# A change to a kernel

A Trainium2 kernel in Tile. Each change is traced through the code before it is run; then its result is given, and at the end why.

## The inputs

From the reference program:

~~~python
D_MODEL = 2048
BATCH = 1
SEQ = 512
DEPTH = 1
CHUNK = 64
D_MIX = D_MODEL
D_HGRN = D_MIX // 2
HGRN_HEAD_DIM = 128
HGRN_HEADS = D_HGRN // HGRN_HEAD_DIM
D_SSM = D_MIX - D_HGRN
SSM_HEAD_DIM = 64
SSM_HEADS = D_SSM // SSM_HEAD_DIM
SSM_GROUPS = 4
SSM_HPG = SSM_HEADS // SSM_GROUPS
SSM_STATE = 128
SSM_CONV = 4
SSM_CONV_DIM = D_SSM + 2 * SSM_GROUPS * SSM_STATE
D_IN_PROJ = 4 * D_HGRN + D_SSM + SSM_CONV_DIM + SSM_HEADS
D_FF = 5632
FFN_CONV = 3
N_MOD = 6
EPS = 1e-6
DT_MIN = 1e-3
DT_MAX = 1e-1
A_MIN = 1.0
A_MAX = 16.0
kernel_name = 'hybrid_hgrn2_ssd_convffn_adaln'
_first_inputs = setup_inputs
_narrow_inputs = setup_inputs
~~~

The reference program's inputs, by name, type and shape:

~~~text
x: float32 [1, 512, 2048]
c: float32 [1, 2048]
w_mod: float32 [1, 2048, 12288]
b_mod: float32 [1, 12288]
norm1_w: float32 [1, 2048]
w_in: float32 [1, 2048, 7184]
hgrn_lb: float32 [2, 1024]
hgrn_gnorm_w: float32 [1, 1024]
ssd_conv_w: float32 [1, 4, 2048]
ssd_conv_b: float32 [1, 2048]
ssd_dt_bias: float32 [1, 16]
ssd_a_log: float32 [1, 16]
ssd_d: float32 [1, 16]
ssd_norm_w: float32 [1, 1024]
w_out: float32 [1, 2048, 2048]
norm2_w: float32 [1, 2048]
ffn_w_up: float32 [1, 2048, 11264]
ffn_conv_w: float32 [1, 3, 11264]
ffn_conv_b: float32 [1, 11264]
ffn_w_down: float32 [1, 5632, 2048]
final_norm_w: float32 [2048]
~~~

## The kernel

This version passes the check below. Parts that the changes do not touch are left out, as marked.

~~~python
from contextlib import ExitStack
import concourse.bass as bass
from concourse import mybir
from concourse._compat import with_exitstack
from concourse.masks import make_identity
F32 = mybir.dt.float32
F32R = mybir.dt.float32r
I8 = mybir.dt.int8
AF = mybir.ActivationFunctionType
ALU = mybir.AluOpType
PSUM = bass.MemoryType.PSUM
P = 128
S = 512
NT = S // P
D = 2048
KT = D // P
DH = 1024
HEADS = 8
GROUPS = 4
HPG = 4
HD = 64
DFF = 5632
NF = DFF // P
EPS = 1e-6
C_Q, C_F, C_V, C_G, C_Z, C_X, C_B, C_C, C_DT = 0, 1024, 2048, 3072, 4096, 5120, 6144, 6656, 7168
SEGMENTS = ((0, 0, 2), (1, 0, 2), (2, 0, 4), (1, 2, 6), (0, 2, 8), (2, 4, 10), (1, 6, 12), (0, 8, 16), (2, 10, 16),
            (1, 12, 16))
LEVELS = (1, 2, 4, 8, 16, 32, 64)
@with_exitstack
def hybrid_block_kernel(
    ctx: ExitStack,
    tc,
    x, c, w_mod, b_mod, norm1_w, w_in, hgrn_lb, hgrn_gnorm_w, ssd_conv_w, ssd_conv_b,
    ssd_dt_bias, ssd_a_log, ssd_d, ssd_norm_w, w_out, norm2_w, ffn_w_up, ffn_conv_w,
    ffn_conv_b, ffn_w_down, final_norm_w, out,
):
# ... lines 37 to 40 left out
    cst = ctx.enter_context(tc.tile_pool(name="cst", bufs=1))
    big = ctx.enter_context(tc.tile_pool(name="big", bufs=15))
    wst = ctx.enter_context(tc.tile_pool(name="wst", bufs=6))
    modp = ctx.enter_context(tc.tile_pool(name="modp", bufs=2))
    tmp = ctx.enter_context(tc.tile_pool(name="tmp", bufs=10))
    sml = ctx.enter_context(tc.tile_pool(name="sml", bufs=3))
    psa = ctx.enter_context(tc.tile_pool(name="psa", bufs=6, space=PSUM))
    psm = ctx.enter_context(tc.tile_pool(name="psm", bufs=2, space=PSUM))
    uid = [0]
    def nm(s):
        uid[0] += 1
        return f"{s}_{uid[0]}"
    def E(dtype=F32, name="e", tag="e"):
        return big.tile([P, 2048], dtype, tag=tag, name=nm(name), bufs={"e": 12, "y": 2, "a": 2}[tag])
    def T(name="t", dtype=F32):
        return tmp.tile([P, 512], dtype, tag="t", name=nm(name))
    def ACC(name="acc"):
        return psa.tile([P, 512], F32, tag="acc", name=nm(name))
    def MIS(name="mis"):
        return psm.tile([P, 512], F32, tag="mis", name=nm(name))
    def SM(cols, name="s"):
        return sml.tile([P, cols], F32, tag=f"s{cols}", name=nm(name))
    def CT(shape, name, dtype=F32):
        return cst.tile(shape, dtype, tag=name, name=name)
    V, A, G, PE = nc.vector, nc.scalar, nc.gpsimd, nc.tensor
    def bc(ap, shape):
        return ap.unsqueeze(len(ap.shape)).broadcast_to(shape)
    ident = CT([P, P], "ident")
    make_identity(nc, ident)
    ones = CT([P, P], "ones")
    V.memset(ones, 1.0)
    tri = CT([P, P], "tri")
    G.affine_select(out=tri, in_=ones, pattern=[[1, P]], base=0, channel_multiplier=-1,
                    compare_op=ALU.is_ge, fill=0.0)
    tri64 = CT([P, P], "tri64")
    V.tensor_copy(out=tri64, in_=tri)
    V.memset(tri64[0:64, 64:128], 0.0)
    suf = CT([P, P], "suf")
    G.affine_select(out=suf, in_=ones, pattern=[[-1, P]], base=-1, channel_multiplier=1,
                    compare_op=ALU.is_ge, fill=0.0)
    l1m = CT([P, P], "l1m")
    V.memset(l1m, 0.0)
    V.tensor_copy(out=l1m[0:64, 0:64], in_=suf[0:64, 0:64])
    V.tensor_scalar(out=l1m[64:128, 64:128], in0=tri[64:128, 64:128], scalar1=-1.0, scalar2=None, op0=ALU.mult)
    expo = CT([P, 32], "expo")
    V.memset(expo, -0.5)
    lmask = {}
    one8 = tmp.tile([P, 256], I8, tag="t", name="one8")
    V.memset(one8, 1)
    for h in LEVELS:
        nb = P // (2 * h)
        m = CT([P, 256], f"lm{h}", I8)
        G.affine_select(out=m, in_=one8, pattern=[[0, 4], [-2 * h, nb], [0, h]], base=0,
                        channel_multiplier=1, compare_op=ALU.is_ge, fill=0.0)
        G.affine_select(out=m, in_=m, pattern=[[0, 4], [2 * h, nb], [0, h]], base=h - 1,
                        channel_multiplier=-1, compare_op=ALU.is_ge, fill=0.0)
        lmask[h] = m
    def vec_t(parts, name, q=nc.gpsimd):
        rows = T(name + "r")
        n = sum(k for _, k in parts)
        r = 0
        for ap, k in parts:
            q.dma_start(out=rows[r:r + k, 0:P], in_=ap)
            r += k
        ps = MIS()
        PE.transpose(out=ps[:, 0:n], in_=rows[0:n, 0:P], identity=ident[0:n, 0:n])
        t = CT([P, n], name)
        V.tensor_copy(out=t, in_=ps[:, 0:n])
        return t
    def r1(ap):
        return ap.rearrange("o (r p) -> (o r) p", p=P)
    def r2(ap):
        return ap.rearrange("o w (r p) -> (o w r) p", p=P)
    cT = vec_t([(r1(c), KT)], "cT", nc.sync)
    csig = SM(KT)
    A.activation(out=csig, in_=cT, func=AF.Sigmoid)
    V.tensor_tensor(out=cT, in0=cT, in1=csig, op=ALU.mult)
    def wchunk(dram, k0, nk, pieces):
        raw = wst.tile([P, 2, 512], F32, tag="raw", name=nm("raw"))
        hi = wst.tile([P, 2, 512], F32R, tag="hi", name=nm("whi"), bufs=2)
        lo = wst.tile([P, 2, 512], F32R, tag="lo", name=nm("wlo"), bufs=2)
        o = w = 0
        parts = []
        for c0, n in pieces:
            nc.sync.dma_start(
                out=raw[:, 0:nk, o:o + n],
                in_=dram[k0 * P:(k0 + nk) * P, c0:c0 + n].rearrange("(k p) n -> p k n", p=P))
            if n < P:
                shp = [P, nk, P // n, n]
                parts.append((hi[:, 0:nk, o:o + P].rearrange("p k (r n) -> p k r n", n=n),
                              lo[:, 0:nk, o:o + P].rearrange("p k (r n) -> p k r n", n=n),
                              raw[:, 0:nk, o:o + n].unsqueeze(2).broadcast_to(shp)))
            else:
                w = o + n
            o += n
        if w:
            parts.insert(0, (hi[:, 0:nk, 0:w], lo[:, 0:nk, 0:w], raw[:, 0:nk, 0:w]))
        with tc.high_priority(offset=600):
            for h_, l_, r_ in parts:
                A.copy(out=h_, in_=r_)
                V.tensor_tensor(out=l_, in0=r_, in1=h_.bitcast(F32), op=ALU.subtract)
        return hi, lo
    def mm3(ps, lh, ll, rh, rl, first, last):
        PE.matmul(out=ps, lhsT=lh, rhs=rh, start=first, stop=False)
        PE.matmul(out=ps, lhsT=lh, rhs=rl, start=False, stop=False)
        PE.matmul(out=ps, lhsT=ll, rhs=rh, start=False, stop=last)
    modT = CT([P, 64], "modT")
    MCOL = {0: 0, 1: 16, 3: 32, 4: 48}
    def mod_unit(part, j2):
        u = part * 8 + j2
        acc = modp.tile([P, 512], F32, tag="macc", name=nm("macc"))[:, 0:256]
        for q in range(4):
            m = wst.tile([P, 4, 256], F32, tag="raw", name=nm("m"))
            nc.sync.dma_start(out=m, in_=wmod[q * 512:(q + 1) * 512, u * 256:(u + 1) * 256].rearrange(
                "(k p) n -> p k n", p=P))
            for k in range(4):
                kt = 4 * q + k
                if kt == 0:
                    V.tensor_scalar(out=acc, in0=m[:, k, :], scalar1=cT[:, kt:kt + 1], scalar2=None, op0=ALU.mult)
                else:
                    V.scalar_tensor_tensor(out=acc, in0=m[:, k, :], scalar=cT[:, kt:kt + 1], in1=acc,
                                           op0=ALU.mult, op1=ALU.add)
            if q < 3:
                yield
        ps = MIS()
        if part in (2, 5):
            PE.matmul(out=ps[:, 0:256], lhsT=ones, rhs=acc, start=True, stop=True)
            g = gates[part][:, j2 * 256:(j2 + 1) * 256]
            V.tensor_tensor(out=g, in0=g, in1=ps[:, 0:256], op=ALU.add)
        else:
            for i in range(2):
                PE.matmul(out=ps[:, i:i + 1], lhsT=acc[:, i * P:(i + 1) * P], rhs=ones[:, 0:1], start=True, stop=True)
            k = 2 * j2
            o = MCOL[part] + k
            V.tensor_tensor(out=modT[:, o:o + 2], in0=ps[:, 0:2], in1=bT[:, part * 16 + k:part * 16 + k + 2],
                            op=ALU.add)
            if part == 4:
                V.scalar_tensor_tensor(out=modT[:, o:o + 2], in0=modT[:, o:o + 2], scalar=1.0, in1=n2T[:, k:k + 2],
                                       op0=ALU.add, op1=ALU.mult)
        yield
    bg = []
    rate, credit = [0], [0]
    def tick(n=None):
        credit[0] += rate[0] if n is None else n
        while credit[0] >= 1:
            credit[0] -= 1
            while bg:
                if next(bg[0], "end") == "end":
                    bg.pop(0)
                else:
                    break
    def mod_pair(j2):
        acc = modp.tile([P, 512], F32, tag="macc", name=nm("macc"))
        for q in range(8):
            m = wst.tile([P, 2, 512], F32, tag="raw", name=nm("m"))
# ... lines 196 to 199 left out
            for k in range(2):
                kt = 2 * q + k
                if kt == 0:
                    V.tensor_scalar(out=acc, in0=m[:, k, :], scalar1=cT[:, kt:kt + 1], scalar2=None, op0=ALU.mult)
                else:
                    V.scalar_tensor_tensor(out=acc, in0=m[:, k, :], scalar=cT[:, kt:kt + 1], in1=acc,
                                           op0=ALU.mult, op1=ALU.add)
            yield
        with tc.high_priority(offset=3000):
            ps = MIS()
            for i in range(4):
                PE.matmul(out=ps[:, i:i + 1], lhsT=acc[:, i * P:(i + 1) * P], rhs=ones[:, 0:1], start=True, stop=True)
            k = 2 * j2
            V.tensor_tensor(out=modT[:, 16 + k:18 + k], in0=ps[:, 0:2], in1=bT[:, 16 + k:18 + k], op=ALU.add)
            V.scalar_tensor_tensor(out=modT[:, 16 + k:18 + k], in0=modT[:, 16 + k:18 + k], scalar=1.0,
                                   in1=n1T[:, k:k + 2], op0=ALU.add, op1=ALU.mult)
            V.tensor_tensor(out=modT[:, k:k + 2], in0=ps[:, 2:4], in1=bT[:, k:k + 2], op=ALU.add)
            make_h1(k)
            make_h1(k + 1)
    gates = {}
    def gate_tile(part):
        g = E(name="gate", tag="a")
        nc.scalar.dma_start(out=g, in_=b_mod[0, part * D:(part + 1) * D].partition_broadcast(P))
        gates[part] = g
    def mod_row(part, j2):
        acc = mod_acc(part * 8 + j2)
        ps = MIS()
        PE.matmul(out=ps[:, 0:256], lhsT=ones, rhs=acc, start=True, stop=True)
        g = gates[part][:, j2 * 256:(j2 + 1) * 256]
        V.tensor_tensor(out=g, in0=g, in1=ps[:, 0:256], op=ALU.add)
    def rstd_of(ssq, n, width):
        ms = SM(n, "ms")
        V.tensor_scalar(out=ms, in0=ssq, scalar1=1.0 / width, scalar2=EPS, op0=ALU.mult, op1=ALU.add)
        r = SM(n, "rstd")
        G.tensor_tensor(out=r, in0=ms, in1=expo[:, 0:n], op=ALU.pow)
        return r
    def rstd_bcast(rs):
        ps = MIS()
        for t in range(NT):
            PE.matmul(out=ps[:, t * P:(t + 1) * P], lhsT=rs[:, t:t + 1].broadcast_to([P, P]), rhs=ident,
                      start=True, stop=True)
        b = T("rstdb")
        A.copy(out=b, in_=ps)
        return b
    def transposed_one(src, dst, k0, t, evac, n=4):
        ps = MIS()
        for j in range(n):
            PE.transpose(out=ps[:, j * P:(j + 1) * P], in_=src[:, (k0 + j) * P:(k0 + j + 1) * P], identity=ident)
        o = dst.rearrange("p (j s) -> p j s", j=4)[:, k0 % 4:k0 % 4 + n, t * P:(t + 1) * P]
        i = ps[:, 0:n * P].rearrange("p (j s) -> p j s", j=n)
        if evac % 2:
            A.copy(out=o, in_=i)
        else:
            V.tensor_copy(out=o, in_=i)
    def modulate(src, kt, rb, a, sh, hi, lo):
        t = T("hm")
        V.scalar_tensor_tensor(out=t, in0=src, scalar=a, in1=rb, op0=ALU.mult, op1=ALU.mult)
        A.activation(out=hi, in_=t, func=AF.Identity, bias=sh)
        V.scalar_tensor_tensor(out=lo, in0=t, scalar=sh, in1=hi.bitcast(F32), op0=ALU.add, op1=ALU.subtract)
    xs_ = [E(name="x") for _ in range(NT)]
    xT = [E(name="xT", tag="a" if q == 3 else "e") for q in range(4)]
    def x_load(t):
        nc.sync.dma_start(out=xs_[t], in_=xd[t * P:(t + 1) * P, :])
    def x_norm(t):
        sq = SM(1, "sq")
        A.activation(out=xbc[t].rearrange("p b s -> p (b s)"), in_=xs_[t], func=AF.Square, accum_out=sq)
        r = rstd_of(sq, 1, D)
        V.tensor_scalar(out=xs_[t], in0=xs_[t], scalar1=r, scalar2=None, op0=ALU.mult)
        for q in range(4):
            transposed_one(xs_[t], xT[q], 4 * q, t, 1)
    p1 = vec_t([(r1(b_mod), 96), (r1(norm1_w), 16), (r1(norm2_w), 16)], "p1")
    bT, n1T, n2T = p1[:, 0:96], p1[:, 96:112], p1[:, 112:128]
    p2 = vec_t([(r1(hgrn_gnorm_w), 8), (r1(ssd_norm_w), 8), (r2(ssd_conv_w), 64), (r1(ssd_conv_b), 16),
                (hgrn_lb.rearrange("l (r p) -> (l r) p", p=P), 16)], "p2")
    gnT, snT, cwT, cbT = p2[:, 0:8], p2[:, 8:16], p2[:, 16:80], p2[:, 80:96]
    lb0, lb1 = p2[:, 96:104], p2[:, 104:112]
    lmx = SM(8)
    V.tensor_tensor(out=lmx, in0=lb0, in1=lb1, op=ALU.max)
    lbT, omlT = CT([P, 8], "lbT"), CT([P, 8], "omlT")
    le0, le1 = SM(8), SM(8)
    V.tensor_tensor(out=le0, in0=lb0, in1=lmx, op=ALU.subtract)
    V.tensor_tensor(out=le1, in0=lb1, in1=lmx, op=ALU.subtract)
    A.activation(out=le0, in_=le0, func=AF.Exp)
    A.activation(out=le1, in_=le1, func=AF.Exp)
    V.tensor_tensor(out=le1, in0=le1, in1=le0, op=ALU.add)
    V.reciprocal(out=le1, in_=le1)
    V.tensor_tensor(out=lbT, in0=le0, in1=le1, op=ALU.mult)
    V.tensor_scalar(out=omlT, in0=lbT, scalar1=-1.0, scalar2=1.0, op0=ALU.mult, op1=ALU.add)
    dtb = CT([16, 1], "dtb")
    nc.gpsimd.dma_start(out=dtb, in_=ssd_dt_bias.rearrange("o h -> h o"))
    an = CT([16, 1], "an")
    nc.gpsimd.dma_start(out=an, in_=ssd_a_log.rearrange("o h -> h o"))
    A.activation(out=an, in_=an, func=AF.Exp)
    V.tensor_scalar(out=an, in0=an, scalar1=-1.0, scalar2=None, op0=ALU.mult)
    dskip = CT([P, 16], "dskip")
    nc.gpsimd.dma_start(out=dskip, in_=ssd_d[0].partition_broadcast(P))
    hhi = [None] * KT
    hlo = [None] * KT
    htiles = {}
    def h_slot(kt):
        q, j = divmod(kt, 4)
        if j == 0:
            htiles[q] = (E(F32R, "hhi"), E(F32R, "hlo"))
        hi, lo = htiles[q]
        hhi[kt], hlo[kt] = hi[:, j * 512:(j + 1) * 512], lo[:, j * 512:(j + 1) * 512]
    def make_h1(kt):
        h_slot(kt)
        t = T("hm")
        src = xT[kt // 4][:, (kt % 4) * 512:(kt % 4 + 1) * 512]
        A.activation(out=t, in_=src, func=AF.Identity, scale=modT[:, 16 + kt:17 + kt], bias=modT[:, kt:kt + 1])
        A.copy(out=hhi[kt], in_=t)
        V.tensor_tensor(out=hlo[kt], in0=t, in1=hhi[kt].bitcast(F32), op=ALU.subtract)
    def make_h2(kt, src, rb):
        h_slot(kt)
        modulate(src, kt, rb, modT[:, 48 + kt:49 + kt], modT[:, 32 + kt:33 + kt], hhi[kt], hlo[kt])
    ytile = []
    def yv(t):
        return ytile[t // 2].rearrange("p (t f) -> p t f", t=2)[:, t % 2, :]
    xbc = {}
    def ssd_block(ps, g, which):
        ch = {0: 2 * g, 1: 2 * g + 1, 2: 8 + g, 3: 12 + g}[which]
        y = T("cy")
        A.activation(out=y, in_=ps, func=AF.Identity, scale=cwT[:, 48 + ch:49 + ch], bias=cbT[:, ch:ch + 1])
        for k in (1, 2, 3):
            V.scalar_tensor_tensor(out=y[:, k:], in0=ps[:, :S - k], scalar=cwT[:, (3 - k) * 16 + ch:(3 - k) * 16 + ch + 1],
                                   in1=y[:, k:], op0=ALU.mult, op1=ALU.add)
        sg = T("csg")
        A.activation(out=sg, in_=y, func=AF.Sigmoid)
        V.tensor_tensor(out=xbc[g][:, which, :], in0=y, in1=sg, op=ALU.mult)
    drm = ctx.enter_context(tc.tile_pool(name="drm", bufs=1, space=bass.MemoryType.DRAM))
    acrow = drm.tile([64, P], F32, tag="acrow", name="acrow")
    dtt = CT([P, 64], "dtt")
    dta = CT([P, 64], "dta")
    negb = CT([P, 16, 4, 2], "negb")
    e3 = CT([P, 3, 64], "e3")
    def ssd_dt(ps):
        n = 16
        xb, r, e, z, z2, p = (T(s) for s in ("xb", "re", "en", "zz", "z2", "pp"))
        xb, r, e, z, z2, p = (t[0:n, :] for t in (xb, r, e, z, z2, p))
        A.activation(out=xb, in_=ps[0:n, :], func=AF.Identity, bias=dtb)
        V.scalar_tensor_tensor(out=e, in0=xb, scalar=-1.0, in1=xb, op0=ALU.mult, op1=ALU.min)
        A.activation(out=e, in_=e, func=AF.Exp)
        V.tensor_scalar(out=z, in0=e, scalar1=2.0, scalar2=None, op0=ALU.add)
        V.reciprocal(out=z, in_=z)
        V.tensor_tensor(out=z, in0=z, in1=e, op=ALU.mult)
        V.tensor_tensor(out=z2, in0=z, in1=z, op=ALU.mult)
        V.tensor_scalar(out=p, in0=z2, scalar1=1.0 / 19, scalar2=None, op0=ALU.mult)
        for k in (17, 15, 13, 11, 9, 7, 5, 3):
            V.scalar_tensor_tensor(out=p, in0=p, scalar=1.0 / k, in1=z2, op0=ALU.add, op1=ALU.mult)
        V.scalar_tensor_tensor(out=p, in0=p, scalar=1.0, in1=z, op0=ALU.add, op1=ALU.mult)
        V.tensor_scalar(out=r, in0=xb, scalar1=0.0, scalar2=None, op0=ALU.max)
        V.scalar_tensor_tensor(out=r, in0=p, scalar=2.0, in1=r, op0=ALU.mult, op1=ALU.add)
        V.tensor_scalar(out=xb, in0=r, scalar1=an, scalar2=None, op0=ALU.mult)
        pt = MIS()
        for t in range(NT):
            PE.transpose(out=pt[:, t * 16:(t + 1) * 16], in_=r[:, t * P:(t + 1) * P], identity=ident[0:16, 0:16])
            PE.transpose(out=pt[:, 64 + t * 16:64 + (t + 1) * 16], in_=xb[:, t * P:(t + 1) * P], identity=ident[0:16, 0:16])
        V.tensor_copy(out=dtt, in_=pt[:, 0:64])
        V.tensor_copy(out=dta, in_=pt[:, 64:128])
        pc = MIS()
        for i, m in enumerate((tri, suf, ones, tri64, l1m)):
            PE.matmul(out=pc[:, i * 64:(i + 1) * 64], lhsT=m, rhs=dta, start=True, stop=True)
        A.activation(out=e3.rearrange("p a b -> p (a b)"), in_=pc[:, 0:192], func=AF.Exp)
        V.tensor_scalar(out=negb[:, :, :, 0].rearrange("p h c -> p c h"),
                        in0=pc[:, 192:256].rearrange("p (c h) -> p c h", h=16),
                        scalar1=-1.0, scalar2=None, op0=ALU.mult)
        V.tensor_copy(out=negb[:, :, :, 1].rearrange("p h c -> p c h"),
                      in_=pc[:, 256:320].rearrange("p (c h) -> p c h", h=16))
        pr = MIS()
        PE.matmul(out=pr[0:64, 0:P], lhsT=dta, rhs=tri64, start=True, stop=True)
        ar = T("acr")
        V.tensor_copy(out=ar[0:64, 0:P], in_=pr[0:64, 0:P])
        nc.gpsimd.dma_start(out=acrow, in_=ar[0:64, 0:P])
    def ssd_mix(g):
        xb = xbc[g]
        eac = e3[:, 0, :].rearrange("p (c h) -> p c h", h=16)
        dec = e3[:, 1, :].rearrange("p (c h) -> p c h", h=16)
        cdb = e3[:, 2, :].rearrange("p (c h) -> p c h", h=16)
        dt3 = dtt.rearrange("p (c h) -> p c h", h=16)
        hs = slice(4 * g, 4 * g + 4)
        if not ytile:
# ... lines 381 to 384 left out
        def ycols(cp):
            return ytile[cp].rearrange("p (t f) -> p t f", t=2)[:, :, g * 256:(g + 1) * 256]
        def h4(ap):
            return ap.rearrange("p c (h f) -> p c h f", h=4)
        ps = MIS()
        for t in range(NT):
            PE.matmul(out=ps[:, t * P:(t + 1) * P], lhsT=xb[:, 2, t * P:(t + 1) * P],
                      rhs=xb[:, 3, t * P:(t + 1) * P], start=True, stop=True)
            yield 0
        cbm = T("cbm")
        V.tensor_tensor(out=cbm.rearrange("p (c t) -> p c t", c=4), in0=ps.rearrange("p (c t) -> p c t", c=4),
                        in1=tri.unsqueeze(1).broadcast_to([P, 4, P]), op=ALU.mult)
        mt = {}
        def decay(h):
            hh = 4 * g + h
            m = mt[h] = T("mm")
            nc.gpsimd.dma_start(out=m.rearrange("p (c t) -> p c t", c=4),
                                in_=acrow.rearrange("(c h) t -> h c t", h=16)[hh].partition_broadcast(P))
            m8 = m.rearrange("p (a t) -> p a t", a=8)
            V.tensor_tensor(out=m8, in0=m8, in1=bc(negb[:, hh, :, :].rearrange("p c b -> p (c b)"), [P, 8, 64]),
                            op=ALU.add)
            V.tensor_scalar(out=m, in0=m, scalar1=0.0, scalar2=None, op0=ALU.min)
            A.activation(out=m, in_=m, func=AF.Exp)
            V.tensor_tensor(out=m, in0=m, in1=cbm, op=ALU.mult)
        decay(0)
        for cp in range(2):
            ps = MIS()
            for cc in range(2):
                for b in range(2):
                    t = 2 * cp + cc
                    PE.transpose(out=ps[:, cc * 256 + b * P:cc * 256 + (b + 1) * P], in_=xb[:, b, t * P:(t + 1) * P],
                                 identity=ident)
                    yield 0
            xv = ps.rearrange("p (c h f) -> p c h f", c=2, h=4)
# ... lines 419 to 421 left out
            V.tensor_tensor(out=h4(ycols(cp)), in0=xv,
                            in1=bc(dskip[:, hs].unsqueeze(1).broadcast_to([P, 2, 4]), shp), op=ALU.mult)
            V.tensor_tensor(out=h4(xdec[:, c2, :]), in0=h4(xdt[:, c2, :]), in1=bc(dec[:, c2, hs], shp), op=ALU.mult)
        bt = xb[:, 2, :].rearrange("p (c n) -> p c n", c=4)
        ps = MIS()
        for t in range(NT):
            PE.transpose(out=ps[:, t * P:(t + 1) * P], in_=xb[:, 2, t * P:(t + 1) * P], identity=ident)
            yield 0
        A.copy(out=bt, in_=ps.rearrange("p (c f) -> p c f", c=4))
        yield 3
        hst = []
        pst = None
        for cch in range(3):
            if cch % 2 == 0:
                pst = MIS()
            pc = pst[:, (cch % 2) * 256:(cch % 2 + 1) * 256]
            PE.matmul(out=pc, lhsT=bt[:, cch, :], rhs=xdec[:, cch, :], start=True, stop=True)
            yield 0
            hn = xb[:, cch // 2, (cch % 2) * 256:(cch % 2 + 1) * 256]
            if cch == 0:
                V.tensor_copy(out=hn, in_=pc)
# ... lines 443 to 447 left out
        for h in range(4):
            if h < 3:
                decay(h + 1)
            ps = MIS()
            for cch in range(4):
                PE.matmul(out=ps[:, cch * HD:(cch + 1) * HD], lhsT=mt[h][:, cch * P:(cch + 1) * P],
                          rhs=xdt[:, cch, h * HD:(h + 1) * HD], start=True, stop=True)
                yield 0
# ... lines 456 to 459 left out
            if h < 3:
                ps = MIS()
                cch = h + 1
                PE.matmul(out=ps[:, 0:256], lhsT=xb[:, 3, cch * P:(cch + 1) * P], rhs=hst[h], start=True, stop=True)
                t = T("yo")[:, 0:256]
                V.tensor_tensor(out=t.rearrange("p (h f) -> p h f", h=4),
# ... lines 466 to 473 left out
    def ov(t):
        return otile[t // 2].rearrange("p (t f) -> p t f", t=2)[:, t % 2, :]
    def hgrn_f(ps, h, f, k):
        A.activation(out=f, in_=ps, func=AF.Sigmoid)
        V.tensor_scalar(out=f, in0=f, scalar1=omlT[:, h:h + 1], scalar2=lbT[:, h:h + 1], op0=ALU.mult, op1=ALU.add)
        A.activation(out=k, in_=ps, func=AF.Sigmoid, scale=-1.0)
        V.tensor_scalar(out=k, in0=k, scalar1=omlT[:, h:h + 1], scalar2=None, op0=ALU.mult)
    def hgrn_q(ps):
        q = T("q")
        A.activation(out=q, in_=ps, func=AF.Sigmoid)
        V.tensor_tensor(out=q, in0=q, in1=ps, op=ALU.mult)
        return q
    def hgrn_mix(h, f, k, q):
        vt = vtiles[h // 4].rearrange("p (c n) -> p c n", c=4)[:, :, (h % 4) * P:(h % 4 + 1) * P]
        ps = MIS()
# ... lines 489 to 493 left out
        V.tensor_tensor(out=att.rearrange("p (c t) -> p c t", c=4), in0=ps.rearrange("p (c t) -> p c t", c=4),
                        in1=ident.unsqueeze(1).broadcast_to([P, 4, P]), op=ALU.mult)
        V.tensor_tensor(out=q, in0=q, in1=f, op=ALU.mult)
        yield 2
        tcur = f
        for lv in LEVELS:
            nb = S // (2 * lv)
            ps = MIS()
            npc = P // (2 * lv)
            qv = q.rearrange("p (b two j) -> p b two j", two=2, j=lv)
            kv = k.rearrange("p (b two j) -> p b two j", two=2, j=lv)
            for cch in range(4):
                PE.matmul(out=ps[:, cch * 64:(cch + 1) * 64], lhsT=k[:, cch * P:(cch + 1) * P],
                          rhs=qv[:, cch * npc:(cch + 1) * npc, 1, :], start=True, stop=True)
                if cch < 3:
                    yield 0
            tv = tcur.rearrange("p (b two) -> p b two", two=2)
            V.tensor_tensor(out=qv[:, :, 1, :], in0=qv[:, :, 1, :], in1=bc(tv[:, :, 0], [P, nb, lv]), op=ALU.mult)
            V.tensor_tensor(out=kv[:, :, 0, :], in0=kv[:, :, 0, :], in1=bc(tv[:, :, 1], [P, nb, lv]), op=ALU.mult)
            av = att.rearrange("p (b two j) -> p b two j", two=2, j=lv)[:, :, 1, :]
            V.copy_predicated(out=av, mask=lmask[lv].rearrange("p (b j) -> p b j", j=lv),
                              data=ps[:, 0:256].rearrange("p (b j) -> p b j", j=lv))
            V.tensor_tensor(out=tv[:, :, 0], in0=tv[:, :, 0], in1=tv[:, :, 1], op=ALU.mult)
            tcur = tv[:, :, 0]
            yield 2
        kt_ = T("Kt")[:, 0:3 * P]
        ps = MIS()
        for cch in range(3):
            PE.transpose(out=ps[:, cch * P:(cch + 1) * P], in_=k[:, cch * P:(cch + 1) * P], identity=ident)
            yield 0
        A.copy(out=kt_, in_=ps[:, 0:3 * P])
        yield 1
        ps = MIS()
        for cch in range(3):
            sl = slice(cch * P, (cch + 1) * P)
            PE.matmul(out=ps[:, sl], lhsT=kt_[:, sl], rhs=vt[:, cch, :], start=True, stop=True)
            yield 0
        st = T("st")
        V.tensor_copy(out=st[:, 0:P], in_=ps[:, 0:P])
        for cch in (1, 2):
            V.scalar_tensor_tensor(out=st[:, cch * P:(cch + 1) * P], in0=st[:, (cch - 1) * P:cch * P],
                                   scalar=tcur[:, cch:cch + 1], in1=ps[:, cch * P:(cch + 1) * P],
                                   op0=ALU.mult, op1=ALU.add)
        po = MIS()
        for cch in range(4):
            sl = slice(cch * P, (cch + 1) * P)
            PE.matmul(out=po[:, sl], lhsT=att[:, sl], rhs=vt[:, cch, :], start=True, stop=(cch == 0))
            yield 0
            if cch > 0:
                PE.matmul(out=po[:, sl], lhsT=q[:, sl], rhs=st[:, (cch - 1) * P:cch * P], start=False, stop=True)
                yield 0
        if not otile:
            otile.extend([E(name="o"), E(name="o")])
        for cp in range(2):
            A.copy(out=otile[cp].rearrange("p (t f) -> p t f", t=2)[:, :, h * P:(h + 1) * P],
                   in_=po[:, cp * 256:(cp + 1) * 256].rearrange("p (t f) -> p t f", t=2))
        sq = SM(4, "osq")
        for cch in range(4):
            junk = SM(P, "junk")
            A.activation(out=junk, in_=ov(cch)[:, h * P:(h + 1) * P], func=AF.Square, accum_out=sq[:, cch:cch + 1])
        r = rstd_of(sq, 4, P)
        V.tensor_copy(out=orstd[:, h, :], in_=r)
    active, waiting = [], []
    def small(n=1):
        for g_ in active:
            g_[1] -= 1
        for _ in range(n):
            while len(active) < 2 and waiting:
                active.append([waiting.pop(0), 0])
            for g_ in active:
                if g_[1] <= 0:
                    active.remove(g_)
                    w = next(g_[0], None)
                    if w is not None:
                        g_[1] = w
                        active.append(g_)
                    break
    def drain():
        while active or waiting:
            small()
    def feat_group(pieces, blocks, chunk_src=win, kts=range(0, KT, 2), accs=None, span=(0, KT)):
        accs = accs or [ACC() for _ in blocks]
        for k0 in kts:
            hi, lo = wchunk(chunk_src, k0, 2, pieces)
            tick()
            for kk in range(2):
                kt = k0 + kk
                for a_, b_ in zip(accs, blocks):
                    lh, ll = hi[:, kk, b_], lo[:, kk, b_]
                    mm3(a_, lh, ll, hhi[kt], hlo[kt], kt == span[0], kt == span[1] - 1)
                    small()
        return accs
    def tok_group(dram, c0, lhi, llo, order, w=512):
        accs = [ACC()[:, 0:w] for _ in range(NT)]
        n = len(order)
        for i in range(0, n, 2):
            hi, lo = wchunk(dram, order[i], 2, [(c0, w)])
            tick()
            for kk in range(2):
                kt = order[i] + kk
                for t in range(NT):
                    ts = slice(t * P, (t + 1) * P)
                    mm3(accs[t], lhi[kt][:, ts], llo[kt][:, ts], hi[:, kk, 0:w], lo[:, kk, 0:w],
                        i + kk == 0, i + kk == n - 1)
                    small()
        return accs
    def bl(i):
        return slice(i * P, (i + 1) * P)
    sets = {
        0: [([(C_X, 256), (C_B, P), (C_C, P)], [(0, 0), (0, 1), (0, 2), (0, 3)]),
            ([(C_X + 256, 256)], [(1, 0), (1, 1)])],
        1: [([(C_X + 512, 256), (C_B + 2 * P, P), (C_C + 2 * P, P)], [(2, 0), (2, 1), (2, 2), (2, 3)]),
            ([(C_B + P, P), (C_C + P, P)], [(1, 2), (1, 3)])],
        2: [([(C_X + 768, 256), (C_B + 3 * P, P), (C_C + 3 * P, P)], [(3, 0), (3, 1), (3, 2), (3, 3)]),
            ([(C_DT, 16)], [None])],
    }
    for g in range(4):
        xbc[g] = E(name="xbc").rearrange("p (b s) -> p b s", b=4)
    dtraw = T("dtraw")[0:16, :]
    steps = [(p, q) for p in range(8) for q in range(9)]
    gens = [mod_pair(p) for p in range(8)]
    def advance(p, q=8):
        while steps and steps[0] <= (p, q):
            next(gens[steps.pop(0)[0]], None)
    x_load(0)
    x_load(1)
    advance(0, 0)
    x_load(2)
    advance(0, 1)
    x_load(3)
    for t in range(NT):
        x_norm(t)
        advance(0, 2 + t)
    seen = set()
    n_piece = 0
    for st, k0, k1 in SEGMENTS:
        accs = [[ACC() for _ in b] for _, b in sets[st]]
        for ka in range(k0, k1, 2):
            advance(ka // 2)
            for (pieces, blocks), ac in zip(sets[st], accs):
                feat_group(pieces, [bl(i) for i in range(len(blocks))], kts=[ka], accs=ac, span=(k0, k1))
            n_piece += 1
            tgt = n_piece * 3
            advance(*divmod(9 + tgt, 9))
        for (_, blocks), ac in zip(sets[st], accs):
            for b_, a_ in zip(blocks, ac):
                src, d_ = (a_[0:16, :], dtraw) if b_ is None else (a_, xbc[b_[0]][:, b_[1], :])
                if st not in seen:
                    A.copy(out=d_, in_=src)
                else:
                    V.tensor_tensor(out=d_, in0=d_, in1=src, op=ALU.add)
                if k1 == KT and b_ is not None:
                    ssd_block(d_, *b_)
        if k1 == KT and st == 2:
            ssd_dt(dtraw)
        seen.add(st)
    for g in (0, 3, 2, 1):
        waiting.append(ssd_mix(g))
    for grp in range(2):
        accs = tok_group(win, C_V + 512 * grp, hhi, hlo, list(range(KT)))
        vt = E(name="v")
        vtiles[grp] = vt
        for t in range(NT):
            A.copy(out=vt[:, t * 512:(t + 1) * 512], in_=accs[t])
    bg.extend(mod_unit(4, j) for j in range(8))
    for pr in range(4):
# ... lines 660 to 670 left out
    for j in range(2):
        accs = tok_group(win, C_Z + 512 * j, hhi, hlo, list(range(KT)))
        ysq = SM(8, "ysq")
        for t in range(NT):
            sg = T("zs")
            A.activation(out=sg, in_=accs[t], func=AF.Sigmoid)
            V.tensor_tensor(out=sg, in0=sg, in1=accs[t], op=ALU.mult)
            yo = yv(t)[:, j * 512:(j + 1) * 512]
            V.tensor_tensor(out=yo, in0=yo, in1=sg, op=ALU.mult)
            for i in range(2):
                A.activation(out=sg[:, 0:256], in_=yo[:, i * 256:(i + 1) * 256], func=AF.Square,
                             accum_out=ysq[:, 2 * t + i:2 * t + i + 1])
        r = rstd_of(ysq, 8, 256)
        for t in range(NT):
            yo = yv(t)[:, j * 512:(j + 1) * 512]
            for i in range(2):
                V.tensor_scalar(out=yo[:, i * 256:(i + 1) * 256], in0=yo[:, i * 256:(i + 1) * 256],
                                scalar1=r[:, 2 * t + i:2 * t + i + 1], scalar2=None, op0=ALU.mult)
    mhi, mlo = [None] * KT, [None] * KT
    mt_ = {}
    def make_mix(kt):
        q, j = divmod(kt, 4)
        if q not in mt_:
            mt_[q] = (E(F32R, "mhi"), E(F32R, "mlo"))
        hi, lo = mt_[q][0][:, j * 512:(j + 1) * 512], mt_[q][1][:, j * 512:(j + 1) * 512]
        mhi[kt], mlo[kt] = hi, lo
        src, col, w = (ov, kt, gnT[:, kt:kt + 1]) if kt < 8 else (yv, kt - 8, snT[:, kt - 8:kt - 7])
        ps = MIS()
        for t in range(NT):
            PE.transpose(out=ps[:, t * P:(t + 1) * P], in_=src(t)[:, col * P:(col + 1) * P], identity=ident)
        A.activation(out=hi, in_=ps, func=AF.Copy, scale=w)
        V.scalar_tensor_tensor(out=lo, in0=ps, scalar=w, in1=hi.bitcast(F32), op0=ALU.mult, op1=ALU.subtract)
    for j in range(2):
        accs = tok_group(win, C_G + 512 * j, hhi, hlo, list(range(KT)))
        if j:
            drain()
        for kt in range(8 + 4 * j, 12 + 4 * j):
            make_mix(kt)
        for t in range(NT):
            sg = T("gs")
            A.activation(out=sg, in_=accs[t], func=AF.Sigmoid)
            V.tensor_tensor(out=sg, in0=sg, in1=accs[t], op=ALU.mult)
            for i in range(4):
# ... lines 714 to 718 left out
    for kt in range(8):
        make_mix(kt)
    x1 = []
    for t in range(NT):
        x1t = E(name="x1")
        nc.sync.dma_start(out=x1t, in_=xd[t * P:(t + 1) * P, :])
        x1.append(x1t)
    x1T = []
    ssq2 = CT([P, 4, 5], "ssq2")
    for q in range(4):
        x1T.append(E(name="x1T", tag=("y", "y", "a", "e")[q]))
# ... lines 730 to 740 left out
    V.tensor_reduce(out=ssqs, in_=ssq2, op=ALU.add, axis=mybir.AxisListType.X)
    rb = rstd_bcast(rstd_of(ssqs, 4, D))
    for kt in range(KT):
# ... lines 744 to 750 left out
        ps = MIS()
        PE.transpose(out=ps[:, 0:2 * NF], in_=rows[0:2 * NF, 0:P], identity=ident[0:2 * NF, 0:2 * NF])
        V.tensor_copy(out=fcw[:, i * 2 * NF:(i + 1) * 2 * NF], in_=ps[:, 0:2 * NF])
    rows = T("fr")
    nc.scalar.dma_start(out=rows[0:2 * NF, 0:P], in_=r1(ffn_conv_b))
    ps = MIS()
    PE.transpose(out=ps[:, 0:2 * NF], in_=rows[0:2 * NF, 0:P], identity=ident[0:2 * NF, 0:2 * NF])
    V.tensor_copy(out=fcb, in_=ps[:, 0:2 * NF])
# ... lines 759 to 762 left out
    def conv3(ps, ch):
        y = T("fy")
        A.activation(out=y, in_=ps, func=AF.Identity, scale=fcw[:, 4 * NF + ch:4 * NF + ch + 1], bias=fcb[:, ch:ch + 1])
        V.scalar_tensor_tensor(out=y[:, 1:], in0=ps[:, :S - 1], scalar=fcw[:, 2 * NF + ch:2 * NF + ch + 1], in1=y[:, 1:],
                               op0=ALU.mult, op1=ALU.add)
        V.scalar_tensor_tensor(out=y[:, 2:], in0=ps[:, :S - 2], scalar=fcw[:, ch:ch + 1], in1=y[:, 2:],
                               op0=ALU.mult, op1=ALU.add)
        return y
# ... lines 771 to 783 left out
    def down(p):
        for q in range(4):
            accs = tok_group(wdn, q * 512, ahi, alo, list(range(4 * p, 4 * p + 4)))
            cs = slice(q * 512, (q + 1) * 512)
            for t in range(NT):
                m = T("g2")
                V.tensor_tensor(out=m, in0=accs[t], in1=gates[5][:, cs], op=ALU.mult)
                V.tensor_tensor(out=x1[t][:, cs], in0=x1[t][:, cs], in1=m, op=ALU.add)
    def down_last(p):
        whi, wlo = [], []
        for q in range(4):
            whi.append(E(F32R, "dhi").rearrange("p (k n) -> p k n", k=4))
            wlo.append(E(F32R, "dlo").rearrange("p (k n) -> p k n", k=4))
            for h in range(2):
                raw = wst.tile([P, 2, 512], F32, tag="raw", name=nm("raw"))
# ... lines 799 to 829 left out
    NP = NF // 4
# ... lines 831 to 840 left out
_INS = ['x', 'c', 'w_mod', 'b_mod', 'norm1_w', 'w_in', 'hgrn_lb', 'hgrn_gnorm_w', 'ssd_conv_w', 'ssd_conv_b',
        'ssd_dt_bias', 'ssd_a_log', 'ssd_d', 'ssd_norm_w', 'w_out', 'norm2_w', 'ffn_w_up', 'ffn_conv_w',
        'ffn_conv_b', 'ffn_w_down', 'final_norm_w']
_OUTS = [((1, 512, 2048), 'float32')]
def kernel(**inputs):
# ... lines 846 to 851 left out
    for name in _INS:
        a = _np.ascontiguousarray(inputs[name])
        arrays[f"in_{name}_dram"] = a
        args.append(nc.dram_tensor(f"in_{name}_dram", a.shape, mybir.dt.from_np(a.dtype), kind="ExternalInput").ap())
    for i, (shape, dtype) in enumerate(_OUTS):
        import numpy as np
        args.append(nc.dram_tensor(f"out_{i}_dram", shape, mybir.dt.from_np(np.dtype(dtype)), kind="ExternalOutput").ap())
# ... lines 859 to 863 left out
~~~

## The check

Each version is built for the chip and then run in the instruction-level simulator with its race detector on. The run must end, and the outputs must be finite and agree with the reference within bounds. A version can fail by a data race, a semaphore race, a deadlock, NaN or inf, wrong values, a read of memory that it has not written, or a refusal by the build. The simulator fills memory that was never written with NaN and refuses most reads of bytes that still belong to an earlier tile. Tile gives a tile its slot at its first write; tiles of one tag take their slots in the order in which the code first writes them, while other ready work may be reordered; a deadlock over slots is found when the kernel is built.

## Change 1, to the kernel above

~~~diff
--- before.py
+++ after.py
@@ -84,17 +84,6 @@
     V.tensor_scalar(out=l1m[64:128, 64:128], in0=tri[64:128, 64:128], scalar1=-1.0, scalar2=None, op0=ALU.mult)
     expo = CT([P, 32], "expo")
     V.memset(expo, -0.5)
-    lmask = {}
-    one8 = tmp.tile([P, 256], I8, tag="t", name="one8")
-    V.memset(one8, 1)
-    for h in LEVELS:
-        nb = P // (2 * h)
-        m = CT([P, 256], f"lm{h}", I8)
-        G.affine_select(out=m, in_=one8, pattern=[[0, 4], [-2 * h, nb], [0, h]], base=0,
-                        channel_multiplier=1, compare_op=ALU.is_ge, fill=0.0)
-        G.affine_select(out=m, in_=m, pattern=[[0, 4], [2 * h, nb], [0, h]], base=h - 1,
-                        channel_multiplier=-1, compare_op=ALU.is_ge, fill=0.0)
-        lmask[h] = m
     def vec_t(parts, name, q=nc.gpsimd):
         rows = T(name + "r")
         n = sum(k for _, k in parts)
@@ -115,6 +104,8 @@
     csig = SM(KT)
     A.activation(out=csig, in_=cT, func=AF.Sigmoid)
     V.tensor_tensor(out=cT, in0=cT, in1=csig, op=ALU.mult)
+    p1 = vec_t([(r1(b_mod), 96), (r1(norm1_w), 16), (r1(norm2_w), 16)], "p1")
+    bT, n1T, n2T = p1[:, 0:96], p1[:, 96:112], p1[:, 112:128]
     def wchunk(dram, k0, nk, pieces):
         raw = wst.tile([P, 2, 512], F32, tag="raw", name=nm("raw"))
         hi = wst.tile([P, 2, 512], F32R, tag="hi", name=nm("whi"), bufs=2)
@@ -258,41 +249,13 @@
         V.scalar_tensor_tensor(out=lo, in0=t, scalar=sh, in1=hi.bitcast(F32), op0=ALU.add, op1=ALU.subtract)
     xs_ = [E(name="x") for _ in range(NT)]
     xT = [E(name="xT", tag="a" if q == 3 else "e") for q in range(4)]
+    ssq1 = SM(4, "ssq1")
     def x_load(t):
         nc.sync.dma_start(out=xs_[t], in_=xd[t * P:(t + 1) * P, :])
     def x_norm(t):
-        sq = SM(1, "sq")
-        A.activation(out=xbc[t].rearrange("p b s -> p (b s)"), in_=xs_[t], func=AF.Square, accum_out=sq)
-        r = rstd_of(sq, 1, D)
-        V.tensor_scalar(out=xs_[t], in0=xs_[t], scalar1=r, scalar2=None, op0=ALU.mult)
         for q in range(4):
-            transposed_one(xs_[t], xT[q], 4 * q, t, 1)
-    p1 = vec_t([(r1(b_mod), 96), (r1(norm1_w), 16), (r1(norm2_w), 16)], "p1")
-    bT, n1T, n2T = p1[:, 0:96], p1[:, 96:112], p1[:, 112:128]
-    p2 = vec_t([(r1(hgrn_gnorm_w), 8), (r1(ssd_norm_w), 8), (r2(ssd_conv_w), 64), (r1(ssd_conv_b), 16),
-                (hgrn_lb.rearrange("l (r p) -> (l r) p", p=P), 16)], "p2")
-    gnT, snT, cwT, cbT = p2[:, 0:8], p2[:, 8:16], p2[:, 16:80], p2[:, 80:96]
-    lb0, lb1 = p2[:, 96:104], p2[:, 104:112]
-    lmx = SM(8)
-    V.tensor_tensor(out=lmx, in0=lb0, in1=lb1, op=ALU.max)
-    lbT, omlT = CT([P, 8], "lbT"), CT([P, 8], "omlT")
-    le0, le1 = SM(8), SM(8)
-    V.tensor_tensor(out=le0, in0=lb0, in1=lmx, op=ALU.subtract)
-    V.tensor_tensor(out=le1, in0=lb1, in1=lmx, op=ALU.subtract)
-    A.activation(out=le0, in_=le0, func=AF.Exp)
-    A.activation(out=le1, in_=le1, func=AF.Exp)
-    V.tensor_tensor(out=le1, in0=le1, in1=le0, op=ALU.add)
-    V.reciprocal(out=le1, in_=le1)
-    V.tensor_tensor(out=lbT, in0=le0, in1=le1, op=ALU.mult)
-    V.tensor_scalar(out=omlT, in0=lbT, scalar1=-1.0, scalar2=1.0, op0=ALU.mult, op1=ALU.add)
-    dtb = CT([16, 1], "dtb")
-    nc.gpsimd.dma_start(out=dtb, in_=ssd_dt_bias.rearrange("o h -> h o"))
-    an = CT([16, 1], "an")
-    nc.gpsimd.dma_start(out=an, in_=ssd_a_log.rearrange("o h -> h o"))
-    A.activation(out=an, in_=an, func=AF.Exp)
-    V.tensor_scalar(out=an, in0=an, scalar1=-1.0, scalar2=None, op0=ALU.mult)
-    dskip = CT([P, 16], "dskip")
-    nc.gpsimd.dma_start(out=dskip, in_=ssd_d[0].partition_broadcast(P))
+            transposed_one(xs_[t], xT[q], 4 * q, t, q)
+        A.activation(out=xbc[t].rearrange("p b s -> p (b s)"), in_=xs_[t], func=AF.Square, accum_out=ssq1[:, t:t + 1])
     hhi = [None] * KT
     hlo = [None] * KT
     htiles = {}
@@ -304,11 +267,8 @@
         hhi[kt], hlo[kt] = hi[:, j * 512:(j + 1) * 512], lo[:, j * 512:(j + 1) * 512]
     def make_h1(kt):
         h_slot(kt)
-        t = T("hm")
         src = xT[kt // 4][:, (kt % 4) * 512:(kt % 4 + 1) * 512]
-        A.activation(out=t, in_=src, func=AF.Identity, scale=modT[:, 16 + kt:17 + kt], bias=modT[:, kt:kt + 1])
-        A.copy(out=hhi[kt], in_=t)
-        V.tensor_tensor(out=hlo[kt], in0=t, in1=hhi[kt].bitcast(F32), op=ALU.subtract)
+        modulate(src, kt, rb1[0], modT[:, 16 + kt:17 + kt], modT[:, kt:kt + 1], hhi[kt], hlo[kt])
     def make_h2(kt, src, rb):
         h_slot(kt)
         modulate(src, kt, rb, modT[:, 48 + kt:49 + kt], modT[:, 32 + kt:33 + kt], hhi[kt], hlo[kt])
@@ -332,11 +292,14 @@
     dta = CT([P, 64], "dta")
     negb = CT([P, 16, 4, 2], "negb")
     e3 = CT([P, 3, 64], "e3")
-    def ssd_dt(ps):
-        n = 16
-        xb, r, e, z, z2, p = (T(s) for s in ("xb", "re", "en", "zz", "z2", "pp"))
-        xb, r, e, z, z2, p = (t[0:n, :] for t in (xb, r, e, z, z2, p))
-        A.activation(out=xb, in_=ps[0:n, :], func=AF.Identity, bias=dtb)
+    def ssd_dt(src):
+        pt = MIS()
+        for t in range(NT):
+            PE.transpose(out=pt[:, t * 16:(t + 1) * 16], in_=src[0:16, t * P:(t + 1) * P], identity=ident[0:16, 0:16])
+        xb, e, z, z2, p = (T(s_)[:, 0:64] for s_ in ("xb", "en", "zz", "z2", "pp"))
+        def c4(t_):
+            return t_.rearrange("p (c h) -> p c h", c=4)
+        V.tensor_tensor(out=c4(xb), in0=c4(pt[:, 0:64]), in1=dtb.unsqueeze(1).broadcast_to([P, 4, 16]), op=ALU.add)
         V.scalar_tensor_tensor(out=e, in0=xb, scalar=-1.0, in1=xb, op0=ALU.mult, op1=ALU.min)
         A.activation(out=e, in_=e, func=AF.Exp)
         V.tensor_scalar(out=z, in0=e, scalar1=2.0, scalar2=None, op0=ALU.add)
@@ -347,15 +310,9 @@
         for k in (17, 15, 13, 11, 9, 7, 5, 3):
             V.scalar_tensor_tensor(out=p, in0=p, scalar=1.0 / k, in1=z2, op0=ALU.add, op1=ALU.mult)
         V.scalar_tensor_tensor(out=p, in0=p, scalar=1.0, in1=z, op0=ALU.add, op1=ALU.mult)
-        V.tensor_scalar(out=r, in0=xb, scalar1=0.0, scalar2=None, op0=ALU.max)
-        V.scalar_tensor_tensor(out=r, in0=p, scalar=2.0, in1=r, op0=ALU.mult, op1=ALU.add)
-        V.tensor_scalar(out=xb, in0=r, scalar1=an, scalar2=None, op0=ALU.mult)
-        pt = MIS()
-        for t in range(NT):
-            PE.transpose(out=pt[:, t * 16:(t + 1) * 16], in_=r[:, t * P:(t + 1) * P], identity=ident[0:16, 0:16])
-            PE.transpose(out=pt[:, 64 + t * 16:64 + (t + 1) * 16], in_=xb[:, t * P:(t + 1) * P], identity=ident[0:16, 0:16])
-        V.tensor_copy(out=dtt, in_=pt[:, 0:64])
-        V.tensor_copy(out=dta, in_=pt[:, 64:128])
+        V.tensor_scalar(out=xb, in0=xb, scalar1=0.0, scalar2=None, op0=ALU.max)
+        V.scalar_tensor_tensor(out=dtt, in0=p, scalar=2.0, in1=xb, op0=ALU.mult, op1=ALU.add)
+        V.tensor_tensor(out=c4(dta), in0=c4(dtt), in1=an.unsqueeze(1).broadcast_to([P, 4, 16]), op=ALU.mult)
         pc = MIS()
         for i, m in enumerate((tri, suf, ones, tri64, l1m)):
             PE.matmul(out=pc[:, i * 64:(i + 1) * 64], lhsT=m, rhs=dta, start=True, stop=True)
@@ -599,6 +556,18 @@
         return accs
     def bl(i):
         return slice(i * P, (i + 1) * P)
+    lmask = {}
+    def level_masks():
+        one8 = tmp.tile([P, 256], I8, tag="t", name="one8")
+        V.memset(one8, 1)
+        for h in LEVELS:
+            nb = P // (2 * h)
+            m = CT([P, 256], f"lm{h}", I8)
+            G.affine_select(out=m, in_=one8, pattern=[[0, 4], [-2 * h, nb], [0, h]], base=0,
+                            channel_multiplier=1, compare_op=ALU.is_ge, fill=0.0)
+            G.affine_select(out=m, in_=m, pattern=[[0, 4], [2 * h, nb], [0, h]], base=h - 1,
+                            channel_multiplier=-1, compare_op=ALU.is_ge, fill=0.0)
+            lmask[h] = m
     sets = {
         0: [([(C_X, 256), (C_B, P), (C_C, P)], [(0, 0), (0, 1), (0, 2), (0, 3)]),
             ([(C_X + 256, 256)], [(1, 0), (1, 1)])],
@@ -624,6 +593,33 @@
     for t in range(NT):
         x_norm(t)
         advance(0, 2 + t)
+    rb1 = [rstd_bcast(rstd_of(ssq1, 4, D))]
+    level_masks()
+    advance(0, 8)
+    p2 = vec_t([(r1(hgrn_gnorm_w), 8), (r1(ssd_norm_w), 8), (r2(ssd_conv_w), 64), (r1(ssd_conv_b), 16),
+                (hgrn_lb.rearrange("l (r p) -> (l r) p", p=P), 16)], "p2")
+    gnT, snT, cwT, cbT = p2[:, 0:8], p2[:, 8:16], p2[:, 16:80], p2[:, 80:96]
+    lb0, lb1 = p2[:, 96:104], p2[:, 104:112]
+    lmx = SM(8)
+    V.tensor_tensor(out=lmx, in0=lb0, in1=lb1, op=ALU.max)
+    lbT, omlT = CT([P, 8], "lbT"), CT([P, 8], "omlT")
+    le0, le1 = SM(8), SM(8)
+    V.tensor_tensor(out=le0, in0=lb0, in1=lmx, op=ALU.subtract)
+    V.tensor_tensor(out=le1, in0=lb1, in1=lmx, op=ALU.subtract)
+    A.activation(out=le0, in_=le0, func=AF.Exp)
+    A.activation(out=le1, in_=le1, func=AF.Exp)
+    V.tensor_tensor(out=le1, in0=le1, in1=le0, op=ALU.add)
+    V.reciprocal(out=le1, in_=le1)
+    V.tensor_tensor(out=lbT, in0=le0, in1=le1, op=ALU.mult)
+    V.tensor_scalar(out=omlT, in0=lbT, scalar1=-1.0, scalar2=1.0, op0=ALU.mult, op1=ALU.add)
+    dtb = CT([P, 16], "dtb")
+    nc.gpsimd.dma_start(out=dtb, in_=ssd_dt_bias[0].partition_broadcast(P))
+    an = CT([P, 16], "an")
+    nc.gpsimd.dma_start(out=an, in_=ssd_a_log[0].partition_broadcast(P))
+    A.activation(out=an, in_=an, func=AF.Exp)
+    V.tensor_scalar(out=an, in0=an, scalar1=-1.0, scalar2=None, op0=ALU.mult)
+    dskip = CT([P, 16], "dskip")
+    nc.gpsimd.dma_start(out=dskip, in_=ssd_d[0].partition_broadcast(P))
     seen = set()
     n_piece = 0
     for st, k0, k1 in SEGMENTS:
~~~

### Trace

1. The diff, hunk by hunk.
- Mask block removed from the head (`one8`, tag "t"; `lm{h}` in `cst`).
- `p1`, with `bT, n1T, n2T`, moves up behind `cT`.
- `ssq1 = SM(4, "ssq1")` (tag s4) is new. `x_norm` drops the scaling and SM(1) work, transposes raw `xs_[t]` with `evac` = q, then squares into `xbc[t]` with `accum_out=ssq1[:, t:t + 1]`. The `p2`, lower-bound, `dtb`, `an` and `dskip` block leaves this place.
- `make_h1` calls `modulate` with `rb1[0]`.
- `ssd_dt(src)` transposes first and works on [P, 64].
- `level_masks()` is defined beside `bl`.
- After the x loop: `rb1` (tag "t", one MIS bank), `level_masks()`, `advance(0, 8)`, then the `p2` block with `dtb` and `an` now [P, 16].

2. Is any moved name read before it is bound? `steps` holds (p, q) with q 0..8. `advance(0, 0)` and `advance(0, 1)` run the first two trips of `mod_pair(0)`. The x loop runs `advance(0, 2 + t)`, so t=0 reaches (0,2), t=1 (0,3), t=3 (0,5). `mod_pair` has eight yields, one per q, so its tail with `make_h1(0)` and `make_h1(1)` runs on the ninth `next`, step (0,8). That comes only in the new `advance(0, 8)`, after `rb1 = [...]`. The tail also reads `bT` and `n1T`, bound far above. Closed by the position of `rb1`.

3. Names bound late: `cwT`, `cbT`, `dtb`, `an` are read in `ssd_block` and `ssd_dt`, first called inside the SEGMENTS loop when `k1 == KT`, which follows the block. `lbT`, `omlT`, `lmask`, `gnT`, `snT`, `dskip` are read in `hgrn_f`, `hgrn_mix`, `make_mix` and `ssd_mix`, all run later still. `hgrn_mix` is partly left out, but its printed read `lmask[lv]` finds all seven keys from `LEVELS`. No early read remains among the printed lines.

4. Is the arithmetic of the first norm preserved? Before, x was scaled by r per token, transposed, then a·x+sh. Now xT holds raw x with features on partitions and tokens on the free axis, so r must vary along the free axis. `rstd_bcast` multiplies `rs[:, t:t+1].broadcast_to([P, P])` as lhsT with `ident`: out[m, n] = sum over k of rs[k]·ident[k, n] = rs[n]. Column block t covers tokens 128t to 128t+127, and `transposed_one` puts t at `t * P:(t + 1) * P`. These match. `modulate` forms (src·a)·rb, then hi = t + sh and lo = (t + sh) − hi, the same value split in two.

5. Who writes `ssq1`? Trip t=0 writes column 0, t=1 column 1, t=3 column 3, each by one Square over 2048 features. `rstd_of(ssq1, 4, D)` reads all four, after the loop. Every column has a writer. Tag s4 has three slots: `ssq1`, `ms`, `rstd` take exactly three, each with readers that finish without needing a fourth. No cycle arises there.

6. `xbc[t]` as scratch for the squares: later `A.copy(out=d_, in_=src)` overwrites it in a segment before reads. `xbc` is filled before the x loop. Tile orders this write after the Square. Closed.

7. Slots of tag "e", 12 of them. First writes: x0..x3 (4), xT0..xT2 (3; the fourth is tag "a"), xbc0..3 (4), total 11. Then hhi takes the twelfth, and hlo of q=0 needs an x tile released. x0 is released after its transposes and Square, none of which need h tiles. With the four x tiles gone: 7, plus q=0 9, q=1 11, and q=2 needs 13, so one xT must be gone: xT0 ends with `make_h1(3)`, before `make_h1(8)`. q=3 then needs 15 against three xT releases at most; xT0 and xT1 end with `make_h1(7)`, leaving 5 + 8 = 13, and xT2 ends with `make_h1(11)`, giving 12. It fits exactly, in trace order. Do h tiles wait on `rb1` in a cycle? `rb1` depends on the Squares, which need xs and xbc, and on no h tile.

8. Does the long-lived `rb1` choke tag "t" with ten slots? It lives from before `make_h1(0)` until `make_h1(15)`. Were slots taken strictly round, sixteen `hm` tiles would wrap onto it; but slots come from a free pool, so it simply holds one. `dtraw` may hold another from its first copy. Eight remain; `make_h1` needs one `hm` at a time, `ssd_block` two. The order rstdb, one8, hm, hm, p2r has no tile waiting on a later one. At `ssd_dt`, five T tiles plus `dtraw` make six.

9. PSUM: MIS has two banks. rb's bank frees on `A.copy(out=b, in_=ps)`; the tail's bank of `mod_pair(0)` frees on the two adds into `modT`; then `p2`. The tail runs at high priority but writes its bank after rb's in code order, and rb's needs nothing of the tail. In `ssd_dt`, `pt` frees at the add of `dtb`, then `pc`, then `pr`. No hold-and-wait.

10. `ssd_dt` shapes: `src[0:16, t*P:(t+1)*P]` is [16, 128], identity [16, 16], output [128, 16] at columns 16t. Last trip covers 48..63. `c4` gives c=4, h=16, and `dtb.unsqueeze(1).broadcast_to([P, 4, 16])` is per head. The add has one PSUM input, on VectorE, which the Trainium skill's PSUM page allows. Then e = min(−xb, xb) and the series are elementwise; xb becomes max(xb, 0) after `e` was formed; `dtt` = 2p + xb; `dta` = dtt·an. Consumers read "(c h)" with h=16, the same layout as the old transposes gave. All 64 columns are written. The dropped `n` and `r` have no reader left in the printed lines.

11. `dtb` and `an` load `ssd_dt_bias[0].partition_broadcast(P)` and `ssd_a_log[0].partition_broadcast(P)` into [P, 16]; the old rearrange "o h" proves two dims with h=16, so the shape holds, and all 128 partitions are filled. `an` then gets Exp and −1 over the whole tile. Space grows by under 200 bytes per partition.

12. Alternating evacuation: q=0, 2 on VectorE, q=1, 3 on ScalarE, into different xT tiles, 128 columns per block. Both read PSUM legally. The removed V scaling took a wait with it, and the transposes now depend directly on the load DMA through the tile's history.

13. Weighing: no fault was found. The riskiest new access is `rb1[0]` inside `make_h1`, both for its binding and its held slot; `rb1 = [rstd_bcast(rstd_of(ssq1, 4, D))]` before `advance(0, 8)` closes the first, and the free-pool allocation closes the second. The forecast is that the version passes.

Verdict before the run: it passes the check (chance of passing: 90 in 100).

### Result

The version passed the check.

## Why change 1 passed

A near version deadlocked:

~~~text
DeadlockException: Deadlock detected!
Tile pp_357_2022 (needed by I-2030, InstTensorScalarPtr from kernel.py::309) is waiting for a slot of tag 's64' of pool 'sml' (bufs=3); all of that tag's slots are held by xb_353_2018, z2_356_2021, zz_355_2020.
Tile v_459_2646 (needed by I-2647, InstTensorCopy from kernel.py::653) is waiting for a slot of tag 'e' of pool 'big' (bufs=12); all of that tag's slots are held by hhi_134_754, hhi_207_1182, hhi_281_1618, hhi_50_326, hlo_135_755, hlo_208_1183, hlo_282_1619, hlo_51_327, xbc_15_134, xbc_16_135, xbc_17_136, xbc_18_137.
[cut]
~~~

From that version to this one:

~~~diff
--- before.py
+++ after.py
@@ -297,5 +297,5 @@
         for t in range(NT):
             PE.transpose(out=pt[:, t * 16:(t + 1) * 16], in_=src[0:16, t * P:(t + 1) * P], identity=ident[0:16, 0:16])
-        xb, e, z, z2, p = (SM(64, s_) for s_ in ("xb", "en", "zz", "z2", "pp"))
+        xb, e, z, z2, p = (T(s_)[:, 0:64] for s_ in ("xb", "en", "zz", "z2", "pp"))
         def c4(t_):
             return t_.rearrange("p (c h) -> p c h", c=4)
~~~

The tightest place in the new `ssd_dt` is the number of work tiles alive at the first write of `p`. `xb`, `z` and `z2` are all read later: `z2` by the loop over `k`, `z` by the multiply after it, and `xb` by `V.tensor_scalar(out=xb, in0=xb, scalar1=0.0, ...)`. So four tiles must be alive together. `e` is already free, since its last reader is the multiply into `z`.

The line that keeps this right is `xb, e, z, z2, p = (T(s_)[:, 0:64] for s_ in ("xb", "en", "zz", "z2", "pp"))`. It uses tag "t", which has ten slots. Even all six `T` tiles of `ssd_dt`, `acr` included, plus `dtraw` make seven.

The near version used `SM(64, s_)`, tag "s64" in a pool with three slots. Its message names `pp_357_2022` waiting while `xb`, `z2` and `zz` hold all three. `en` is not among the holders, which agrees with the count. The second entry, `v` waiting on tag "e" behind four `xbc` and eight h tiles, is likely a consequence, because `ssd_mix` reads what `ssd_dt` produces.

The deciding rule, that a tag shares its `bufs` slots and a tile waits for a free one, comes from the code's pool sizes and the message.

The trace in hindsight. Step 8 decided it by counting the `ssd_dt` tiles against the ten slots of tag "t". It has one wrong count: "five T tiles plus `dtraw` make six". `ar = T("acr")` is a sixth, so the total is seven, still below ten. Step 7 counts correctly: eleven "e" tiles before the first `hhi`, twelve at the end of the h tiles. Step 2 counts eight yields of `mod_pair`, some of whose load lines are left out. The result settles the slot doubts over `rb1`, tag "e" and the two MIS banks for the build; it settles nothing about a run on a chip.

To carry over. When work tiles of a rewritten elementwise chain get a pool tag, count how many are still to be read at each first write and compare that with the slots of that tag.
